# A change to a kernel

A Trainium2 kernel in Tile for eight cores. Each change is traced through the code before it is run; then its result is given, and at the end why.

## The inputs

From the reference program:

~~~python
D_MODEL = 1024
BATCH = 1
SEQ = 1024
DEPTH = 1
N_ATTN_HEADS = 8
HEAD_DIM = 64
ATTN_WIDTH = N_ATTN_HEADS * HEAD_DIM
N_CONV_GROUPS = 8
CONV_GROUP_DIM = 64
CONV_WIDTH = N_CONV_GROUPS * CONV_GROUP_DIM
CONV_KSIZE = 3
D_FF = 2816
Q_BLOCK = 128
N_SUBLAYERS = 3
N_MOD = 3
EPS = 1e-6
FFN_RES_WEIGHT = 0.5
MIX_IN_WIDTH = 3 * CONV_WIDTH + 3 * ATTN_WIDTH + 2 * D_MODEL
kernel_name = "hybrid_shortconv_stickbreaking_macaron_block"
_drawn_inputs = setup_float32
def setup_float32(seed: int = 0) -> dict:
    key = jax.random.key(0)
    ks = jax.random.split(key, 24)
    f32 = jnp.float32
    L, D = DEPTH, D_MODEL
    def nrm(k, shape, s):
        return jax.random.normal(k, shape, f32) * s
    return {
        "x": nrm(ks[0], (BATCH, SEQ, D), 1.0),
        "c": nrm(ks[1], (BATCH, D), 1.0),
        "w_ada": nrm(ks[2], (L, D, N_SUBLAYERS * N_MOD * D), 0.5 * D ** -0.5),
        "b_ada": nrm(ks[3], (L, N_SUBLAYERS * N_MOD * D), 0.02),
        "norm1_g": 1.0 + nrm(ks[4], (L, D), 0.02),
        "ffn1_w_gu": nrm(ks[5], (L, D, 2 * D_FF), D ** -0.5),
        "ffn1_w_down": nrm(ks[6], (L, D_FF, D), D_FF ** -0.5),
        "norm2_g": 1.0 + nrm(ks[7], (L, D), 0.02),
        "w_mix_in": nrm(ks[8], (L, D, MIX_IN_WIDTH), D ** -0.5),
        "b_merge": nrm(ks[9], (L, 2, D), 0.02),
        "conv_w": nrm(ks[10], (L, CONV_KSIZE, CONV_WIDTH), CONV_KSIZE ** -0.5),
        "w_conv_out": nrm(ks[11], (L, CONV_WIDTH, D), CONV_WIDTH ** -0.5),
        "w_attn_out": nrm(ks[12], (L, ATTN_WIDTH, D), ATTN_WIDTH ** -0.5),
        "w_out": nrm(ks[13], (L, D, D), D ** -0.5),
        "norm3_g": 1.0 + nrm(ks[14], (L, D), 0.02),
        "ffn2_w_gu": nrm(ks[15], (L, D, 2 * D_FF), D ** -0.5),
        "ffn2_w_down": nrm(ks[16], (L, D_FF, D), D_FF ** -0.5),
        "final_g": 1.0 + nrm(ks[17], (D,), 0.02),
    }
def setup_float32(seed=0):
    import zlib
    import numpy as np
    out = dict(_drawn_inputs(seed))
    spreads = {}
    factors = {'norm1_g': 8.0,
     'norm2_g': 7.217,
     'b_merge': 8.0,
     'norm3_g': 64.0,
     'final_g': 8.093,
     'w_attn_out': 3.04}
    for name, (base, spread) in spreads.items():
        noise = np.random.default_rng([zlib.crc32(name.encode()), seed]).standard_normal(out[name].shape)
        drawn = base * np.exp(spread * noise) if base else spread * noise
        out[name] = __import__('jax').numpy.asarray(drawn.astype(out[name].dtype))
    for name, factor in factors.items():
        out[name] = (out[name] * factor).astype(out[name].dtype)
    return out
def setup_inputs():
    return {k: jnp.asarray(v).astype(jnp.bfloat16) for k, v in setup_float32(0).items()}
~~~

## The kernel

This version passes the check below. Parts that the changes do not touch are left out, as marked.

~~~python
import contextlib
import itertools
import concourse.bass as bass
import concourse.tile as tile
from concourse import mybir
BF = mybir.dt.bfloat16
F32 = mybir.dt.float32
ALU = mybir.AluOpType
AF = mybir.ActivationFunctionType
AX = mybir.AxisListType
GROUPS = [list(range(8))]
ALL = ("core_a", "core_b", "hbm")
P = 128
H = 64
EPS = 1e-6
HS = 2816 // 8
HT = ((0, 128), (128, 128), (256, 96))
NEG = -1.0e30
def input_shard_spec():
    return {
        "x": (None, ALL, None),
        "c": (None, ALL),
        "w_ada": (None, ALL, None),
        "ffn1_w_down": (None, ALL, None),
        "ffn2_w_down": (None, ALL, None),
    }
def kernel(tc, ins, outs):
    nc = tc.nc
    pid = nc.sync.partition_id()
    pidv = nc.vector.partition_id()
    pidg = nc.gpsimd.partition_id()
    paced = []
    def load(out, in_, depth=0, eng=None, after=None):
        i = (eng or nc.sync).dma_start(out=out, in_=in_)
        prev = [after] if after is not None else []
        if depth:
            if len(paced) >= depth:
                prev.append(paced[-depth])
            paced.append(i)
        for p in prev:
            tc.add_manual_dep(i.ins, p.ins.name,
                              mybir.DependencyInfo(mybir.DependencyClass.Sync, mybir.DependencyReason.DATA),
                              reason="pace weight loads")
        return i
    with (
        tc.sbuf_pool(name="wp", bufs=1) as wp,
        tc.sbuf_pool(name="ap", bufs=1) as ap,
# ... lines 48 to 52 left out
    ):
# ... lines 54 to 56 left out
        def exchange(name, dst, sems, hold=None):
            if hold is not None:
                tc.hold_ready_signals(GROUPS, sent_by[hold].ins, stream=name)
            with tc.collective(replica_groups=GROUPS, shared_outs=[d[:] for d in dst], sems=sems, stream=name) as cc:
                with tc.issue_after(sent_by[order[-1]].ins) if order else contextlib.nullcontext():
                    yield cc
            sent_by[name] = cc.last_trigger
            order.append(name)
        def b1(name, shape=None, dt=F32):
            return pb.tile(shape or [P, 512], dt, name=name, tag="b1")
        def b2(name):
            return pa.tile([P, 1024], F32, name=name, tag="b2")
        xr = ap.tile([P, 1024], BF, name="xr", tag="t0")
        for c in range(2):
            load(xr[:, c * 512:(c + 1) * 512], ins["x"][0, :, c * 512:(c + 1) * 512])
        craw = ap.tile([P, 1], BF, name="craw")
        load(craw[:], ins["c"][0, :].rearrange("(p o) -> p o", o=1), eng=nc.scalar)
        wada = wp.tile([P, 9216], BF, name="wada", tag="Wg")
        load(wada[:, 0:2048], ins["w_ada"][0, :, 0:2048])
        vec = ap.tile([P, P], BF, name="vec")
        load(vec[0:72, :], ins["b_ada"][0, :].rearrange("(j p) -> j p", p=P))
        for i, nm in enumerate(("norm1_g", "norm2_g", "norm3_g")):
            load(vec[72 + 8 * i:80 + 8 * i, :], ins[nm][0, :].rearrange("(j p) -> j p", p=P))
        load(vec[96:112, :], ins["b_merge"][0, :, :].rearrange("t (j p) -> (t j) p", p=P), eng=nc.gpsimd)
        load(vec[112:124, :], ins["conv_w"][0, :, :].rearrange("t (j p) -> (t j) p", p=P), eng=nc.gpsimd)
        fgr = ap.tile([8, P], BF, name="fgr")
        load(fgr[:], ins["final_g"][:].rearrange("(j p) -> j p", p=P), eng=nc.gpsimd)
        def load_gu(nm, tag, depth=0):
            w = wp.tile([P, 8, 2, HS], BF, name=nm + "_s", tag=tag)
            src = ins[nm][0, :, :].rearrange("(k p) (g n) -> p k g n", p=P, g=2)
            for k in range(8):
                load(w[:, k, :, :], src[:, k, :, bass.ds(pid * HS, HS)], depth)
            return w
        def load_dn(nm, tag, depth=0, after=None):
            w = wp.tile([P, 3, 1024], BF, name=nm + "_s", tag=tag)
            src = ins[nm][0, :, :]
            for t in range(2):
                load(w[:, t, :], src[t * P:(t + 1) * P, :], depth, after=after if t == 0 else None)
            load(w[0:96, 2, :], src[256:352, :], depth)
            return w
        D = 3
        wgu1 = load_gu("ffn1_w_gu", "wgu1")
        wd1 = load_dn("ffn1_w_down", "wd1", D)
        for i in range(2048, 9216, 1024):
            load(wada[:, i:i + 1024], ins["w_ada"][0, :, i:i + 1024], D)
        ident = ap.tile([P, P], BF, name="ident")
        nc.gpsimd.memset(ident[:], 0.0)
        nc.gpsimd.affine_select(out=ident[:], in_=ident[:], pattern=[[-1, P]], compare_op=ALU.not_equal,
                                fill=1.0, base=0, channel_multiplier=1)
        nhalf = ap.tile([P, 1], F32, name="nhalf")
        nc.vector.memset(nhalf[:], -0.5)
        epst = ap.tile([P, 1], F32, name="epst")
        nc.vector.memset(epst[:], EPS)
        ones = ap.tile([P, P], BF, name="ones")
        nc.vector.memset(ones[:], 1.0)
        neg1 = ap.tile([P, P], BF, name="neg1")
        nc.vector.memset(neg1[:], -1.0)
        zer = ap.tile([P, P], BF, name="zer")
        nc.vector.memset(zer[:], 0.0)
        hsel = ap.tile([P, 2], F32, name="hsel")
        nc.vector.memset(hsel[:], 0.0)
        nc.vector.memset(hsel[0:64, 0:1], 1.0)
        nc.vector.memset(hsel[64:128, 1:2], 1.0)
        hmask = ap.tile([P, 1], F32, name="hmask")
        nc.vector.tensor_copy(hmask[:], hsel[:, bass.ds(pidv % 2, 1)])
        halo = ap.tile([P, 9, 8], F32, name="halo")
        nc.vector.memset(halo[:, 0, :], 0.0)
        tri = ap.tile([P, P], BF, name="tri")
        nc.gpsimd.affine_select(out=tri[:], in_=neg1[:], pattern=[[-1, P]], compare_op=ALU.is_gt,
                                fill=0.0, base=0, channel_multiplier=1)
        maskn = ap.tile([P, P], BF, name="maskn")
        nc.gpsimd.affine_select(out=maskn[:], in_=zer[:], pattern=[[1, P]], compare_op=ALU.is_gt,
                                fill=NEG, base=0, channel_multiplier=-1)
        scr = ap.tile([P, 1], F32, name="scr")
        def warm(n, bank=b1):
            ps = bank("warm")
            for i in range(n):
                nc.tensor.matmul(ps[:, 0:512].rearrange("p (a b) -> p a b", a=4), lhsT=zer[:],
                                 rhs=zer[:].unsqueeze(1).broadcast_to([P, 4, P]), start=True, stop=True)
        vecT = ap.tile([P, 124], F32, name="vecT")
        mod = ap.tile([P, 72], F32, name="mod")
        def ada_mm(lo, hi, tag):
            ps = b1("psada" + tag)
            for j in range(lo, hi):
                nc.tensor.matmul(ps[:, 2 * (j - lo):2 * (j - lo) + 2], lhsT=wada[:, j * P:(j + 1) * P], rhs=chl[:],
                                 start=True, stop=True)
            return lo, hi, tag, ps
        def ada_send(lo, hi, tag, ps, hold=None):
            n = hi - lo
            mine = ap.tile([P, n], F32, name="mine" + tag)
            mr = nc.vector.tensor_reduce(mine[:], ps[:, 0:2 * n].rearrange("p (n t) -> p n t", t=2), AX.X, ALU.add)
            every = ap.tile([P, 8, n], F32, name="every" + tag)
            with exchange("ada" + tag, [every], 1, hold) as cc:
                recv = cc.sems[0]
                inc = cc.remote_dma_broadcast_einops(every[:], mine[:], remote_sem=recv, repeat="R p f -> S p R f")
                cc.wait_inc(recv, inc, acquire=[every[:]])
            return lo, hi, every, mr
        def ada_sum(lo, hi, every, sent):
            red = ap.tile([P, hi - lo], F32, name="red%d" % lo)
            nc.vector.tensor_reduce(red[:], every[:].rearrange("p r f -> p f r"), AX.X, ALU.add)
            nc.vector.tensor_tensor(mod[:, lo:hi], red[:], vecT[:, lo:hi], ALU.add)
        def gscale(i):
            gs = ap.tile([P, 8], F32, name="gs%d" % i)
            nc.vector.scalar_tensor_tensor(gs[:], in0=mod[:, 24 * i + 8:24 * i + 16], scalar=1.0,
                                           in1=vecT[:, 72 + 8 * i:80 + 8 * i], op0=ALU.add, op1=ALU.mult)
            return gs
        def gate_half(i):
            gh = ap.tile([P, 8], F32, name="gh%d" % i)
            nc.vector.tensor_scalar(gh[:], mod[:, 24 * i + 16:24 * i + 24], 0.5, None, ALU.mult)
            return gh
        nc.scalar.activation(scr[:], epst[:], AF.Silu)
        junk = sp.tile([P, 1024], BF, name="junk", tag="w2", bufs=2)
        ssq = ap.tile([P, 5], F32, name="ssq")
        nc.vector.memset(ssq[:, 4:5], 1024 * EPS)
        cact = ap.tile([P, 1], F32, name="cact")
        for c in range(2):
            a, b, e = 512 * c, 512 * c + 256, 512 * c + 512
            nc.vector.tensor_tensor_reduce(junk[:, a:b], xr[:, a:b], xr[:, a:b], 1.0, 0.0, ALU.mult, ALU.add, ssq[:, 2 * c:2 * c + 1])
            nc.scalar.activation(junk[:, b:e], xr[:, b:e], AF.Square, accum_out=ssq[:, 2 * c + 1:2 * c + 2])
            if c == 0:
                nc.scalar.activation(cact[:], craw[:], AF.Silu)
        inv1 = ap.tile([P, 2], F32, name="inv1")
        nc.vector.tensor_reduce(inv1[:, 0:1], ssq[:], AX.X, ALU.add)
        nc.gpsimd.tensor_tensor(inv1[:, 1:2], inv1[:, 0:1], nhalf[:], ALU.pow)
        warm(8)
        chl = ap.tile([P, 2], BF, name="chl")
        nc.vector.tensor_copy(chl[:, 0:1], cact[:])
        nc.vector.tensor_tensor(chl[:, 1:2], cact[:], chl[:, 0:1], ALU.subtract)
        ada_a = ada_mm(0, 16, "a")
        xn = ap.tile([P, 1024], BF, name="xn", tag="t1")
        nc.vector.tensor_scalar(xn[:], xr[:], inv1[:, 1:2], 32.0, ALU.mult, ALU.mult)
        ada_a = ada_send(*ada_a)
        xnT = ap.tile([P, 8, P], BF, name="xnT", tag="t2")
        xnf = xnT[:].rearrange("p a b -> p (a b)")
        for c in range(2):
            pst = b1("pst", [P, 512], BF)
            for d in range(4):
                nc.tensor.transpose(pst[:, d * P:(d + 1) * P], xn[:, (4 * c + d) * P:(4 * c + d + 1) * P], ident[:])
            (nc.vector.tensor_copy, nc.scalar.copy)[c](xnf[:, c * 512:(c + 1) * 512], pst[:])
        psv = b1("psv", [P, P], BF)
        nc.tensor.transpose(psv[:, 0:124], vec[0:124, :], ident[0:124, 0:124])
        nc.vector.tensor_copy(vecT[:], psv[:, 0:124])
        xT = ap.tile([P, 8, P], BF, name="xT")
        pst2 = b1("pst2", [P, 1024], BF)
        for d in range(8):
            nc.tensor.transpose(pst2[:, d * P:(d + 1) * P], xr[:, d * P:(d + 1) * P], ident[:])
        nc.scalar.copy(xT[:].rearrange("p a b -> p (a b)"), pst2[:])
        psf = b1("psf", [P, 8], BF)
        nc.tensor.transpose(psf[:], fgr[:], ident[0:8, 0:8])
        ada_sum(*ada_a)
        gs1 = gscale(0)
        fgT = ap.tile([P, 8], F32, name="fgT")
        nc.vector.tensor_copy(fgT[:], psf[:])
        warm(4)
        def gather(src, dst, n, chunks, name, hold=None):
            m = 8 // chunks
            with exchange(name, [dst[:, n, :, :, :]], chunks, hold) as cc:
                incs = []
                for i in range(chunks):
                    s = slice(i * m, (i + 1) * m)
                    incs.append(cc.remote_dma_broadcast_einops(
                        dst[:, n, s, :, :], src[:, s, n * H:(n + 1) * H], remote_sem=cc.sems[i],
                        repeat="R p k f -> S p k R f"))
                for i in range(chunks):
                    cc.wait_inc(cc.sems[i], incs[i], acquire=[dst[:, n, i * m:(i + 1) * m, :, :]])
        xna = ap.tile([P, 2, 8, 8, H], BF, name="xna", tag="A2")
        gather(xnT, xna, 0, 4, "xg0")
        scp = ap.tile([P, 1], F32, name="scp")
        with tc.issue_after(sent_by["xg0"].ins):
            nc.gpsimd.tensor_copy(scp[:], hsel[:, bass.ds(pidg % 2, 1)])
        def mod1(n, k):
            v = xna[:, n, k, :, :].rearrange("p r f -> p (r f)")
            nc.vector.tensor_scalar(v, v, gs1[:, k:k + 1], mod[:, k:k + 1], ALU.mult, ALU.add)
        def table(func, after):
            nc.scalar.activation(scr[0:after.shape[0], :], after, func, scale=0.0, bias=epst[0:after.shape[0], :])
        def rows(n):
            return slice(n * H, (n + 1) * H)
        def cols(v, m, f):
            return v.unsqueeze(2).broadcast_to([P, m, f])
        def gate_up(u, wgu, hT, n, t, hooks={}, split=1, bias=None):
            h0, hn = HT[t]
            pg, pu = b1("pg"), b1("pu")
            for g, ps in ((0, pg), (1, pu)):
                for k in range(8):
                    nc.tensor.matmul(ps[0:hn, :], lhsT=wgu[:, k, g, h0:h0 + hn],
                                     rhs=u[:, n, k, :, :].rearrange("p r f -> p (r f)"), start=k == 0, stop=k == 7)
                    if (g, k) in hooks:
                        hooks[g, k]()
            silu_mul(hT, n, t, pg, pu, bias, split)
        def silu_mul(hT, n, t, pg, pu, bias=None, split=1, inv=None, between=None):
            hn = HT[t][1]
            sg = sp.tile([P, 1024], F32, name="sg", tag="spf", bufs=2)
# ... lines 249 to 253 left out
            for q in range(split):
                def part(v):
                    return v.rearrange("p (r f) -> p r f", f=H)[:, :, q * f:(q + 1) * f]
# ... lines 257 to 260 left out
                else:
# ... lines 262 to 264 left out
                    nc.vector.scalar_tensor_tensor(o, in0=u, scalar=bias[0:hn, 2 * t + 1:2 * t + 2], in1=s,
                                                   op0=ALU.add, op1=ALU.mult)
        def gate_up_first(u, wgu, hT, ready):
            ps = [[b1("pg"), b1("pu")] for t in range(2)]
            for k in range(8):
                ready(k)
                for t in range(2):
                    for g in range(2):
                        nc.tensor.matmul(ps[t][g][:], lhsT=wgu[:, k, g, t * P:(t + 1) * P],
                                         rhs=u[:, 0, k, :, :].rearrange("p r f -> p (r f)"), start=k == 0, stop=k == 7)
            for t in range(2):
                silu_mul(hT, 0, t, *ps[t])
        def gate_up_scaled(u, wgu, hT, t, bias, inv, hook=None, between=None):
            ps = [b1("pg"), b1("pu")]
            for k in range(8):
                for g in range(2):
                    nc.tensor.matmul(ps[g][:], lhsT=wgu[:, k, g, t * P:(t + 1) * P],
                                     rhs=u[:, 0, k, :, :].rearrange("p r f -> p (r f)"), start=k == 0, stop=k == 7)
                if hook is not None:
                    hook(k)
            silu_mul(hT, 0, t, *ps, bias=bias, inv=inv, between=between)
        def gate_up_rows(u, wgu, hT, n, between=None, scale=None):
            hr = sp.tile([P, 4, 96], BF, name="hr", tag="part", bufs=8)
            sg = sp.tile([P, 4, 96], F32, name="sg", tag="spf", bufs=2)
            for i in (0, 2):
                ps = pa.tile([P, 2, 256], F32, name="pgr", tag="b2")
                for b in range(2):
                    for k in range(8):
                        nc.tensor.matmul(ps[:, b, 0:192].rearrange("p (g n) -> p g n", g=2),
                                         lhsT=u[:, n, k, 2 * (i + b):2 * (i + b) + 2, :].rearrange("p r f -> p (r f)"),
                                         rhs=wgu[:, k, :, 256:352], start=k == 0, stop=k == 7)
                if scale is not None:
                    if i == 0:
                        w = sp.tile([P, 4, 192], F32, name="gw", tag="spf", bufs=2)
                    for b in range(2):
                        nc.vector.scalar_tensor_tensor(w[:, i + b, :], in0=ps[:, b, 0:192], scalar=scale[0][:, i + b:i + b + 1],
                                                       in1=scale[1][:], op0=ALU.mult, op1=ALU.add)
                    ps = w[:, i:i + 2, :]
                nc.scalar.activation(sg[:, i:i + 2, :], ps[:, :, 0:96], AF.Silu)
                if scale is None:
                    nc.vector.tensor_tensor(hr[:, i:i + 2, :], ps[:, :, 96:192], sg[:, i:i + 2, :], ALU.mult)
                if between is not None and i == 0:
                    between()
            if scale is not None:
                for i in (0, 2):
                    nc.vector.tensor_tensor(hr[:, i:i + 2, :], w[:, i:i + 2, 96:192], sg[:, i:i + 2, :], ALU.mult)
            def turn():
                pt = pa.tile([P, 512], BF, name="ptr", tag="b2")
                for b in range(4):
                    nc.tensor.transpose(pt[0:96, b * P:(b + 1) * P], hr[:, b, :], ident[:])
                nc.vector.tensor_copy(hT[0:96, 2, n, :], pt[0:96, :])
            return turn
        def down(hT, wd, rv, n, name, hold, hooks={}, f=H):
            copies = []
            with exchange(name, [rv], 48 if name == "d10" else 8, hold) as cc:
                incs = []
                pds = {}
                def mm(d, ts):
                    if d not in pds:
                        pds[d] = b1("pd", [P, 8, f])
                    for t in ts:
                        hn = HT[t][1]
                        nc.tensor.matmul(pds[d][:], lhsT=wd[0:hn, t, d * P:(d + 1) * P], rhs=hT[0:hn, t, n, :].rearrange("p (r f) -> p r f", f=H)[:, :, 0:f],
                                         start=t == 0, stop=t == 2)
# ... lines 329 to 332 left out
                for d in range(8):
                    mm(d, (2,) if d < 4 else (0, 1, 2))
                    pd = pds[d]
                    part = sp.tile([P, 8, f], BF, name="part", tag="part", bufs=8)
# ... lines 337 to 344 left out
        def residual(rs, rv, h, hprev, gh, sq, ds):
            f = rs.stop - rs.start
            def add(d, ysum):
                nc.vector.scalar_tensor_tensor(h[:, d, rs], in0=ysum[:], scalar=gh[:, d:d + 1],
                                               in1=hprev[:, d, rs], op0=ALU.mult, op1=ALU.add)
                if d % 2 and sq is not None:
                    nc.scalar.activation(sq[:, d - 1:d + 1, 0:f], h[:, d - 1:d + 1, rs], AF.Square)
            last = None
            for d in ds:
                ysum = sp.tile([P, f], F32, name="ysum", tag="ysum", bufs=3)
# ... lines 355 to 359 left out
        def residual_pe(n, recv, h, hprev, gh, sq, d0):
            ys = b1("ys", [P, 2, H])
            for d in range(2):
                for i in range(8):
                    nc.tensor.matmul(ys[:, d, :], lhsT=ident[:], rhs=recv[:, n, d0 + d, i, :], start=i == 0, stop=i == 7)
            def rest():
                for d in range(2):
                    nc.vector.scalar_tensor_tensor(h[:, d0 + d, rows(n)], in0=ys[:, d, :], scalar=gh[:, d0 + d:d0 + d + 1],
                                                   in1=hprev[:, d0 + d, rows(n)], op0=ALU.mult, op1=ALU.add)
                nc.scalar.activation(sq[:, d0:d0 + 2, :], h[:, d0:d0 + 2, rows(n)], AF.Square)
            return rest
        def new_sq():
            return sp.tile([P, 8, H], BF, name="sq", tag="sq", bufs=2)
        def scaled(h, gs, rs):
            f = rs.stop - rs.start
            t = sp.tile([P, 8, f], F32, name="hn", tag="w2", bufs=2)
            nc.vector.tensor_tensor(t[:], h[:, :, rs], cols(gs[:], 8, f), ALU.mult)
            return t
        def inverse_rms(sq, inv, rs, after=None):
            f = rs.stop - rs.start
            pss = b2("pss")
            for d in range(8):
                nc.tensor.matmul(pss[:, 0:f], lhsT=ones[:], rhs=sq[:, d, :], start=d == 0, stop=d == 7)
            rt = sp.tile([P, H], F32, name="rt", tag="rt", bufs=2)
            nc.scalar.activation(rt[:, 0:f], pss[:, 0:f], AF.Sqrt, scale=1.0 / 1024, bias=epst[:])
            if after is not None:
                table(after, rt[:, 0:1])
            nc.vector.reciprocal(inv[:, rs], rt[:, 0:f])
        def modulated(n, t, inv, i, u, m=4, eng=None):
            eng = eng or nc.vector
            ws = []
            for c in range(0, 8, m):
                w = u[:, c:c + m, rows(n)]
                if i is not None:
                    w = sp.tile([P, m, H], F32, name="mw", tag="ccs", bufs=2)[:]
                eng.tensor_tensor(w, t[:, c:c + m, :], inv[:, rows(n)].unsqueeze(1).broadcast_to([P, m, H]), ALU.mult)
                ws.append(w)
            for c in range(0, 8, m):
                if i is not None:
                    eng.tensor_tensor(u[:, c:c + m, rows(n)], ws[c // m],
                                            cols(mod[:, 24 * i + c:24 * i + c + m], m, H), ALU.add)
        h1 = ap.tile([P, 8, P], F32, name="h1", tag="hA")
        u2 = ap.tile([P, 8, P], BF, name="u2", tag="umod")
        inv2 = ap.tile([P, P], F32, name="inv2")
        hT1 = ap.tile([P, 3, 2, 512], BF, name="hT1", tag="hT")
        recv1 = ap.tile([P, 2, 8, 8, H], BF, name="recv1", tag="A4")
        gate_up_first(xna, wgu1, hT1, lambda k: mod1(0, k))
        turn = gate_up_rows(xna, wgu1, hT1, 0)
        hold = nc.gpsimd.tensor_copy(scp[0:96, :], wd1[0:96, 2, 1023:1024])
        with tc.issue_after(hold.ins):
            gather(xnT, xna, 1, 4, "xg1", "xg0")
        down(hT1, wd1, recv1[:, 0, :, :, :], 0, "d10", "xg0", {"pre": turn})
        for k in range(8):
            mod1(1, k)
        ada_b = ada_send(*ada_mm(16, 72, "b"), hold="xg0")
        sent = ada_b[3]
        ada_sum(*ada_b)
        gh1, gh2, gh3 = gate_half(0), gate_half(1), gate_half(2)
        gs2, gs3 = gscale(1), gscale(2)
        shl = ap.tile([P, 8, 2], BF, name="shl")
        nc.vector.tensor_copy(shl[:, :, 0], mod[:, 48:56])
        nc.vector.tensor_tensor(shl[:, :, 1], mod[:, 48:56], shl[:, :, 0], ALU.subtract)
        sq = new_sq()
        def residual_first(lo, hi):
            return lambda: residual(rows(0), recv1[:, 0, :, :, :], h1, xT, gh1, None, range(lo, hi))
        def square_first(lo, hi):
            for d in range(lo, hi, 2):
                nc.scalar.activation(sq[:, d:d + 2, :], h1[:, d:d + 2, rows(0)], AF.Square)
        def last_first():
            residual_first(7, 8)()
            nc.vector.tensor_tensor(hs[:], h1[:, :, rows(0)], cols(gs2[:], 8, H), ALU.mult)
        hs = sp.tile([P, 8, H], F32, name="hn", tag="w2", bufs=2)
        gate_up(xna, wgu1, hT1, 1, 0, hooks={(1, 7): residual_first(0, 4)})
        gate_up(xna, wgu1, hT1, 1, 1, hooks={(1, 7): residual_first(4, 6)})
        square_first(0, 6)
        residual_first(6, 7)()
        turn = gate_up_rows(xna, wgu1, hT1, 1, last_first)
        square_first(6, 8)
        table(AF.Sqrt, hT1[0:96, 1, 1, 0:1])
        def norm2_first():
            turn()
            inverse_rms(sq, inv2, rows(0))
            modulated(0, hs, inv2, 1, u2)
        copies = down(hT1, wd1, recv1[:, 1, :, :, :], 1, "d11", "adab", {"pre": norm2_first})
        wmi = ins["w_mix_in"][0, :, :].rearrange("(k p) n -> p k n", p=P)
        wcv = wp.tile([P, 8, 1536], BF, name="wcv", tag="Wconv")
        for k in range(8):
            load(wcv[:, k, :], wmi[:, k, 0:1536], 2 if k < 3 else D, after=sent if k == 1 else None)
        wqk = wp.tile([P, 8, 1024], BF, name="wqk", tag="Wqkv_a")
        for k in range(8):
            load(wqk[:, k, :], wmi[:, k, 1536:2560], D)
        wv = wp.tile([P, 8, 512], BF, name="wv", tag="Wqkv_b")
        for k in range(0, 8, 2):
            load(wv[:, k:k + 2, :], wmi[:, k:k + 2, 2560:3072], 2 if k < 4 else D, after=copies[7] if k == 2 else None)
        wgt = wp.tile([P, 8, 2048], BF, name="wgt", tag="Wg")
# ... lines 455 to 458 left out
        def column(ps, w, c0, c, n):
            for k in range(8):
                nc.tensor.matmul(ps[:, c, :], lhsT=w[:, k, c0 + c * P:c0 + (c + 1) * P],
                                 rhs=u2[:, k, rows(n)], start=k == 0, stop=k == 7)
        vc = ap.tile([P, 4, P + 2], F32, name="vc")
        cbs = ap.tile([P, 4, P], F32, name="cbs")
        def conv_steps(n):
# ... lines 466 to 468 left out
            ccs = sp.tile([P, 4, H], F32, name="ccs", tag="ccs", bufs=2)
            nc.scalar.copy(ccs[:], pcc[:, 0:4, :])
            yield lambda: nc.vector.tensor_tensor(vc[:, :, 2 + n * H:2 + (n + 1) * H], pcc[:, 4:8, :], ccs[:], ALU.mult)
            pcb = b1("pcb", [P, 4, H])
            for c in range(4):
# ... lines 474 to 477 left out
        th = ap.tile([P, 16, P], F32, name="th")
        def gate_steps(g):
            for n in range(2):
                pgt = b1("pgt", [P, 8, H])
                for c in range(8):
                    column(pgt, wgt, g * 1024, c, n)
                    if c == 7:
                        yield lambda n=n, pgt=pgt: nc.vector.tensor_tensor(
                            th[:, 8 * g:8 * g + 8, rows(n)], pgt[:], cols(vecT[:, 96 + 8 * g:104 + 8 * g], 8, H), ALU.add)
                    else:
                        yield
        def gate_tanh(gs, rs):
            t = th[:, gs, rs]
            nc.scalar.activation(t, t, AF.Tanh, scale=0.5)
        qks = ap.tile([P, 2, 4, 2, P], BF, name="qks", tag="hB")
        def qk_in(n):
            ps = [b1("pqk", [P, 4, H]) for g in range(2)]
            for g in (1, 0):
                for c in range(4):
                    column(ps[g], wqk, 512 * g, c, n)
                    yield
            nc.scalar.copy(qks[:, 1, :, :, rows(n)], ps[1][:].unsqueeze(2).broadcast_to([P, 4, 2, H]))
            nc.vector.tensor_copy(qks[:, 0, :, :, rows(n)], ps[0][:].unsqueeze(2).broadcast_to([P, 4, 2, H]))
        def step(g, n):
            for _ in range(n):
                next(g, None)
# ... lines 504 to 525 left out
        vs = ap.tile([P, 8, 64], BF, name="vs")
        vsc = nc.vector.tensor_copy(vs[:].rearrange("p a b -> p (a b)"), pv[:])
        qt = ap.tile([P, 8, P], BF, name="qt", tag="t0")
        kt = ap.tile([P, 8, P], BF, name="kt", tag="t1")
        vh = ap.tile([P, 8, 64], BF, name="vh")
        with exchange("qkv", [qt, kt, vh], 3, "d10") as cc:
            incs = []
            for i, (dst, src) in enumerate(((kt, qks[:, 1, :, :, :]), (qt, qks[:, 0, :, :, :]), (vh, vs[:]))):
                s = src.rearrange("p c t f -> p (c t) f") if i < 2 else src
                incs.append(cc.remote_dma_broadcast_einops(dst[:], s, remote_sem=cc.sems[i], rearrange="R p S f -> S p R f"))
            for i, dst in enumerate((kt, qt, vh)):
                cc.wait_inc(cc.sems[i], incs[i], acquire=[dst[:]])
        woo = ap.tile([P, 2, 4, 1024], BF, name="woo", tag="A2")
        wco, wao = woo[:, 0, :, :], woo[:, 1, :, :]
        for w, nm in ((wco, "w_conv_out"), (wao, "w_attn_out")):
            src = ins[nm][0, :, :].rearrange("(k p) n -> p k n", p=P)
            for k in range(4):
                load(w[:, k, :], src[:, k, :], 4, after=vsc if (nm, k) == ("w_conv_out", 0) else None)
        wgu2 = load_gu("ffn2_w_gu", "Wqkv_a", 5)
        wout = [wp.tile([P, 4, 1024], BF, name="wout0", tag="wgu1"), wp.tile([P, 4, 1024], BF, name="wout1", tag="wd1")]
        src = ins["w_out"][0, :, :].rearrange("(k p) n -> p k n", p=P)
        for k in range(8):
            load(wout[k // 4][:, k % 4, :], src[:, k, :], 4)
        qf = qt[:].rearrange("p r f -> p (r f)")
        kz = ap.tile([P, 1024], BF, name="kz", tag="t2")
        nc.vector.tensor_scalar(kz[:], kt[:].rearrange("p r f -> p (r f)"), hmask[:, 0:1], None, ALU.mult)
        conv1 = conv_steps(1)
        next(conv1)()
        hal = ap.tile([P, 4, 2], F32, name="hal")
        nc.vector.tensor_copy(hal[:], vc[:, :, P:P + 2])
        with exchange("halo", [halo[:, 1:9, :]], 1, "d11") as cc:
            i0 = cc.remote_dma_broadcast_einops(halo[:, 1:9, :], hal[:].rearrange("p a b -> p (a b)"),
                                                remote_sem=cc.sems[0], repeat="R p f -> S p R f")
            cc.wait_inc(cc.sems[0], i0, acquire=[halo[:, 1:9, :]])
        vv = ap.tile([P, 8, 2, 64], BF, name="vv")
        for i in range(2):
            nc.vector.tensor_copy(vv[:, :, i, :], vh[:])
        def banks(lo):
            return [(a, b) for a, b in ((lo, 512), (max(lo, 512), 1024)) if a < b]
        def segs(lo):
            return [(lo, lo + P)] + banks(lo + P)
        tris = ap.tile([P, 8192], BF, name="tris", tag="A4")
        spo = [sum(1024 - i * P for i in range(j)) - j * P for j in range(8)]
        sao = [4608 + sum(896 - i * P for i in range(j)) - (j + 1) * P for j in range(7)]
        att = wp.tile([P, 4608 + 4 * 1024], BF, name="att", tag="Wconv")
        def spt(j, a, b):
            return tris[:, spo[j] + a:spo[j] + b]
        def sall(j, a, b):
            return tris[:, sao[j] + a:sao[j] + b]
        att67 = ap.tile([P, 384], BF, name="att67")
        def dt(j, a, b):
            if j > 5:
                o = (j - 6) * P - j * P + (j - 6) * P
                return att67[:, o + a:o + b]
            return att[:, spo[j] + a:spo[j] + b]
        fill = itertools.chain(conv1, gate_steps(0), gate_steps(1))
        late = []
        def gates(n):
            for _ in range(n):
                evac = next(fill, None)
                if evac is not None:
                    late.append(evac)
        def evacuate():
            while late:
                late.pop(0)()
        ct = [sp.tile([P, 4, P], F32, name="ct", tag="w2", bufs=2) for i in range(2)]
        yc = ap.tile([P, 4, P], BF, name="yc")
        def tap(i):
            w = vecT[:, 112 + 4 * i:116 + 4 * i].unsqueeze(2).broadcast_to([P, 4, P])
            return nc.gpsimd.tensor_tensor(ct[min(i, 1)][:], vc[:, :, i:P + i], w, ALU.mult)
        def first():
            nc.gpsimd.tensor_copy(vc[:, :, 0:2], halo[:, bass.ds(pidg, 1), :].rearrange("p o (a b) -> p (o a) b", a=4))
            return tap(0)
        def acc():
            return nc.gpsimd.tensor_tensor(ct[0][:], ct[0][:], ct[1][:], ALU.add)
        conv_ops = [first, lambda: tap(1), acc, lambda: tap(2), acc]
        conv_done = []
        def pool_after(cast):
            with tc.issue_after(cast.ins):
                conv_done.append(conv_ops.pop(0)())
        for j in range(7, -1, -1):
            lo = j * P
            ps = b2("pz")
            for a, b in segs(lo):
                diag = a == lo
                nc.tensor.matmul(ps[:, a:b], lhsT=kz[:, lo:lo + P], rhs=qf[:, a:b], start=True, stop=not diag)
                if diag:
                    nc.tensor.matmul(ps[:, a:b], lhsT=ident[:], rhs=maskn[:], start=False, stop=True)
            spf = sp.tile([P, 1024], F32, name="spf", tag="spf", bufs=2)
            nc.scalar.activation(spf[:, lo:1024], ps[:, lo:1024], AF.Softplus, scale=0.125)
            nc.vector.scalar_tensor_tensor(dt(j, lo, 1024), in0=ps[:, lo:1024], scalar=0.125, in1=spf[:, lo:1024],
                                           op0=ALU.mult, op1=ALU.subtract)
            evacuate()
            with tc.issue_after(conv_done[-1].ins) if conv_done else contextlib.nullcontext():
                cast = nc.gpsimd.tensor_copy(spt(j, lo, 1024), spf[:, lo:1024])
            if j > 1:
                nc.vector.tensor_copy(sall(j - 1, lo, lo + P), spt(j, lo, lo + P))
                if j < 7:
                    nc.vector.tensor_tensor(sall(j - 1, lo + P, 1024), sall(j, lo + P, 1024), spt(j, lo + P, 1024), ALU.add)
            elif j == 0:
                with tc.issue_after(cast.ins):
                    nc.gpsimd.tensor_copy(sall(0, P, 2 * P), spt(1, P, 2 * P))
                    cast = nc.gpsimd.tensor_tensor(sall(0, 2 * P, 1024), sall(1, 2 * P, 1024), spt(1, 2 * P, 1024), ALU.add)
            if j < 5:
                pool_after(cast)
            gates((2, 2, 2, 3, 5, 6, 4, 0)[7 - j])
        table(AF.Exp, spf[:, 0:1])
        po = [b1("po0"), b1("po1")]
        nc.tensor.matmul(po[0][:], lhsT=zer[:], rhs=qf[:, 0:512], start=True, stop=False)
        def shift_bias(ts, psb):
            for t in ts:
                h0, hn = HT[t]
                for g in range(2):
                    for k in range(8):
                        nc.tensor.matmul(psb[0:hn, 2 * t + g, :], lhsT=wgu2[:, k, g, h0:h0 + hn], rhs=shl[:, k, :],
                                         start=k == 0, stop=k == 7)
        walk = (4, 3, 2, 1, 0, 5, 6, 7)
        def exponent(i):
            j = walk[i]
            lo = j * P
            ps = b2("pe")
            for a, b in segs(lo):
                if a > lo:
                    nc.tensor.matmul(ps[:, a:b], lhsT=neg1[:], rhs=sall(j, a, b), start=True, stop=False)
                nc.tensor.matmul(ps[:, a:b], lhsT=tri[:], rhs=spt(j, a, b), start=a == lo, stop=True)
            at = att[:, 4608 + (i % 4) * 1024:5632 + (i % 4) * 1024]
            arg = sp.tile([P, 1024], F32, name="arg", tag="spf", bufs=2)
            nc.vector.tensor_tensor(arg[:, lo:1024], ps[:, lo:1024], dt(j, lo, 1024), ALU.add)
            nc.scalar.activation(at[:, lo:1024], arg[:, lo:1024], AF.Exp)
            return at
        def weighted(i, at):
            j = walk[i]
            for a, b in banks(j * P):
                n = a // 512
                nc.tensor.matmul(po[n][:, a - n * 512:b - n * 512], lhsT=vv[:, j, :, :].rearrange("p a b -> p (a b)"),
                                 rhs=at[:, a:b], start=(j, n) == (4, 1), stop=j == (0, 7)[n])
        ats = [exponent(0)]
        gate_tanh(slice(0, 8), rows(0))
        gates(5)
        ats.append(exponent(1))
        for i in range(2, 8):
            gates((1, 1, 1, 0, 1, 0)[i - 2])
            ats.append(exponent(i))
            if i > 2:
                weighted(i - 3, ats[i - 3])
            if i == 5:
                evacuate()
        gates(1)
        weighted(5, ats[5])
        weighted(6, ats[6])
        with tc.issue_after(conv_done[-1].ins):
            nc.gpsimd.tensor_tensor(yc[:], cbs[:], ct[0][:], ALU.mult)
        def outproj(w, y, n, d0, name):
            ps = b1(name, [P, 4, H])
            for d in range(4):
                for k in range(4):
                    nc.tensor.matmul(ps[:, d, :], lhsT=w[:, k, (d0 + d) * P:(d0 + d + 1) * P], rhs=y[:, k, rows(n)],
                                     start=k == 0, stop=k == 3)
            return ps
        def gated(g, d0, ps, n):
            t = th[:, 8 * g + d0:8 * g + d0 + 4, rows(n)]
            nc.vector.scalar_tensor_tensor(t, in0=t, scalar=1.0, in1=ps[:], op0=ALU.add, op1=ALU.mult)
        def conv_out(n):
            for d0 in (0, 4):
                gated(0, d0, outproj(wco, yc, n, d0, "pya"), n)
        os_ = ap.tile([P, 8, P], BF, name="os_", tag="t2")
        of = os_[:].rearrange("p a b -> p (a b)")
        nc.scalar.copy(of[:, 0:512], po[0][:])
        gate_tanh(slice(0, 8), rows(1))
        gate_tanh(slice(8, 16), rows(0))
        weighted(7, ats[7])
        nc.vector.tensor_copy(of[:, 512:1024], po[1][:])
        og = ap.tile([P, 8, P], BF, name="og", tag="t0")
        with exchange("og", [og], 1) as cc:
            i0 = cc.remote_dma_broadcast_einops(og[:], os_[:], remote_sem=cc.sems[0], rearrange="R p S f -> S p R f")
            cc.wait_inc(cc.sems[0], i0, acquire=[og[:]])
        og2 = ap.tile([P, 4, P], BF, name="og2")
        ogv = og[:].rearrange("p (a t) f -> p a t f", t=2)
        conv_out(0)
        gates(5)
        evacuate()
        gate_tanh(slice(8, 16), rows(1))
        conv_out(1)
        nc.vector.tensor_copy(og2[0:64, :, :], ogv[0:64, :, 0, :])
        i = nc.vector.tensor_copy(og2[64:128, :, :], ogv[64:128, :, 1, :])
        wd2 = load_dn("ffn2_w_down", "Wqkv_b", 4, i)
        bias3 = ap.tile([P, 6], F32, name="bias3")
        psb = pa.tile([P, 6, 2], F32, name="psb", tag="b2")
        shift_bias(range(3), psb)
        h2 = ap.tile([P, 8, P], F32, name="h2", tag="hB")
        inv3 = ap.tile([P, P], F32, name="inv3")
        u3 = ap.tile([P, 8, P], BF, name="u3", tag="t0")
        u3a = wp.tile([P, 2, 8, 8, H], BF, name="u3a", tag="Wconv")
        mg = ap.tile([P, 8, P], BF, name="mg", tag="t1")
        def merged(n, d0):
            gated(1, d0, outproj(wao, og2, n, d0, "pyb"), n)
            (nc.vector, nc.gpsimd)[n].tensor_tensor(mg[:, d0:d0 + 4, rows(n)], th[:, d0:d0 + 4, rows(n)], th[:, 8 + d0:12 + d0, rows(n)], ALU.add)
        hs1 = sp.tile([P, 8, H], F32, name="hn", tag="w2", bufs=2)
        inva = ap.tile([P, 8, H], F32, name="inva", tag="t2")
        sqs = [new_sq() for n in range(2)]
        def mixed(n, d0):
            pw = b1("pw", [P, 4, H])
            for d in range(d0, d0 + 4):
                for k in range(8):
                    nc.tensor.matmul(pw[:, d - d0, :], lhsT=wout[k // 4][:, k % 4, d * P:(d + 1) * P],
                                     rhs=mg[:, k, rows(n)], start=k == 0, stop=k == 7)
            hd = h2[:, d0:d0 + 4, rows(n)]
            def rest():
                w = sp.tile([P, 4, H], F32, name="rw", tag="ccs", bufs=2)
                nc.vector.tensor_tensor(w[:], pw[:], cols(gh2[:, d0:d0 + 4], 4, H), ALU.mult)
                nc.vector.tensor_tensor(hd, w[:], h1[:, d0:d0 + 4, rows(n)], ALU.add)
                nc.scalar.activation(sqs[n][:, d0:d0 + 4, :], hd, AF.Square)
            def scale():
                o = u3[:, d0:d0 + 4, rows(0)] if n == 0 else hs1[:, d0:d0 + 4, :]
                nc.vector.tensor_tensor(o, hd, cols(gs3[:, d0:d0 + 4], 4, H), ALU.mult)
# ... lines 741 to 753 left out
        inverse_rms(sqs[0], inv3, rows(0))
        with exchange("inv", [inva], 1, "og") as cc:
            i0 = cc.remote_dma_broadcast_einops(inva[:], inv3[:, rows(0)], remote_sem=cc.sems[0], repeat="R p f -> S p R f")
            cc.wait_inc(cc.sems[0], i0, acquire=[inva[:]])
# ... lines 758 to 761 left out
        hT2 = ap.tile([P, 3, 2, 512], BF, name="hT2", tag="hT")
        recv2 = ap.tile([P, 2, 8, 8, H], BF, name="recv2", tag="A4")
        h3 = ap.tile([P, 8, P], F32, name="h3", tag="hA")
        inv4 = ap.tile([P, P], F32, name="inv4")
        oT = ap.tile([P, 8, P], BF, name="oT", tag="t2")
        oall = [wp.tile([H, 8, 1024], BF, name="oall0", tag="Wg"), wp.tile([40, 8, 1024], BF, name="oall1", tag="Wconv"),
                wp.tile([24, 8, 1024], BF, name="oall2", tag="Wqkv_a")]
        outv = outs[0][0, :, :].rearrange("(r p) d -> p r d", p=P)
        late_out = []
        def write_out(i, sq, rs, after=None, mid=None):
            f = rs.stop - rs.start
            nc.vector.tensor_tensor(oT[:, :, rs], h3[:, :, rs], cols(fgT[:], 8, f), ALU.mult)
            pss = b2("pso")
            for d in range(8):
                nc.tensor.matmul(pss[0:f, 0:1], lhsT=sq[:, d, 0:f], rhs=ones[:, 0:1], start=d == 0, stop=d == 7)
            rt = sp.tile([P, H], F32, name="rt", tag="rt", bufs=2)
# ... lines 778 to 783 left out
            def send():
                orow = sp.tile([H, 1024], BF, name="orow", tag="w2", bufs=2)
                for c in range(2):
# ... lines 787 to 791 left out
                    else:
                        nc.scalar.activation(orow[0:f, 512:1024], pt[0:f, :], AF.Copy, scale=rt[0:f, 1:2])
                with exchange("out%d" % i, [oall[i]], 1, "d21a" if i else "ug1") as cc:
                    i0 = cc.remote_dma_broadcast_einops(oall[i][:], orow[0:f, :], remote_sem=cc.sems[0], repeat="R p f -> S p R f")
                    cc.wait_inc(cc.sems[0], i0, acquire=[oall[i][:]])
                if i == 0:
                    nc.sync.dma_start(out=outv[0:H // 2], in_=oall[0][0:H // 2])
                    late_out.append(lambda after: load(outv[H // 2:H], oall[0][H // 2:H], after=after))
                else:
                    nc.sync.dma_start(out=outv[rs], in_=oall[i][:])
# ... lines 802 to 807 left out
        def down_last(name):
            with exchange(name, [rb], 4, "ug1") as cc:
                incs = []
                for c in range(4):
# ... lines 812 to 819 left out
                    part = sp.tile([P, 8, 2, F1], BF, name="part", tag="part", bufs=8)
# ... lines 821 to 827 left out
        def reduce_few(rs, d0, m, part, sq):
            f = rs.stop - rs.start
            ys = b1("ys", [P, m, f])
            part(ys)
            def rest():
                w = sp.tile([P, m, f], F32, name="rw", tag="ccs", bufs=2)
                nc.vector.tensor_tensor(w[:], ys[:], cols(gh3[:, d0:d0 + m], m, f), ALU.mult)
                nc.vector.tensor_tensor(h3[:, d0:d0 + m, rs], w[:], h2[:, d0:d0 + m, rs], ALU.add)
                nc.scalar.activation(sq[:, d0:d0 + m, 0:f], h3[:, d0:d0 + m, rs], AF.Square)
            return rest
        def part0(ys):
            for d in range(2):
                for i in range(8):
                    nc.tensor.matmul(ys[:, d, :], lhsT=ident[:], rhs=ra[:, 6 + d, i, :], start=i == 0, stop=i == 7)
        def part1(c0):
            def run(ys):
                for c in range(2):
                    for i in range(8):
                        nc.tensor.matmul(ys[:, 2 * c:2 * c + 2, :].rearrange("p a b -> p (a b)"), lhsT=ident[:],
                                         rhs=rb[:, c0 + c, i, :, :].rearrange("p e f -> p (e f)"), start=i == 0, stop=i == 7)
            return run
        def norm3_rest(k):
            if k != 5:
                return
            inverse_rms(sqs[1], inv3, rows(1), AF.Silu)
            modulated(1, hs1, inv3, 2, u3, eng=nc.gpsimd)
            gather(u3, u3a, 1, 4, "ug1", "og")
        invc = ap.tile([P, 4], F32, name="invc")
        brow = sp.tile([P, 192], F32, name="brow", tag="ccs", bufs=2)
        bhl = ap.tile([96, 2, 2], BF, name="bhl")
        invr = inva[:].rearrange("p r f -> p (r f)")
        def row_scales():
            w = sp.tile([P, 4, P], F32, name="dg", tag="w2", bufs=2)
            nc.vector.tensor_tensor(w[:], invr.rearrange("p (b f) -> p b f", b=4), ident[:].unsqueeze(1).broadcast_to([P, 4, P]), ALU.mult)
            nc.vector.tensor_reduce(invc[:], w[:], AX.X, ALU.add)
        nc.vector.tensor_copy(bhl[:, :, 0], bias3[0:96, 4:6])
        nc.vector.tensor_tensor(bhl[:, :, 1], bias3[0:96, 4:6], bhl[:, :, 0], ALU.subtract)
        bl = sp.tile([96, 4, P], BF, name="bl", tag="part", bufs=8)
# ... lines 866 to 879 left out
        emits = []
        gate_up(u3a, wgu2, hT2, 1, 1, {(0, 3): lambda: emits.append(write_out(0, sq, rows(0), AF.Silu)),
                                       (1, 4): lambda: emits[0]()})
        turn = gate_up_rows(u3a, wgu2, hT2, 1)
        table(AF.Sqrt, hT2[0:96, 1, 1, 0:1])
# ... lines 885 to 896 left out
~~~

## The check

Each version is built for the chip and then run in the instruction-level simulator with its race detector on. The run must end, and the outputs must be finite and agree with the reference within bounds. A version can fail by a data race, a semaphore race, a deadlock, NaN or inf, wrong values, a read of memory that it has not written, or a refusal by the build. The simulator fills memory that was never written with NaN and refuses most reads of bytes that still belong to an earlier tile. Tile gives a tile its slot at its first write; tiles of one tag take their slots in the order in which the code first writes them, while other ready work may be reordered; a deadlock over slots is found when the kernel is built.

## Change 1, to the kernel above

~~~diff
--- before.py
+++ after.py
@@ -121,12 +121,6 @@
         nc.vector.tensor_copy(hmask[:], hsel[:, bass.ds(pidv % 2, 1)])
         halo = ap.tile([P, 9, 8], F32, name="halo")
         nc.vector.memset(halo[:, 0, :], 0.0)
-        tri = ap.tile([P, P], BF, name="tri")
-        nc.gpsimd.affine_select(out=tri[:], in_=neg1[:], pattern=[[-1, P]], compare_op=ALU.is_gt,
-                                fill=0.0, base=0, channel_multiplier=1)
-        maskn = ap.tile([P, P], BF, name="maskn")
-        nc.gpsimd.affine_select(out=maskn[:], in_=zer[:], pattern=[[1, P]], compare_op=ALU.is_gt,
-                                fill=NEG, base=0, channel_multiplier=-1)
         scr = ap.tile([P, 1], F32, name="scr")
         def warm(n, bank=b1):
             ps = bank("warm")
@@ -177,7 +171,14 @@
                 nc.scalar.activation(cact[:], craw[:], AF.Silu)
         inv1 = ap.tile([P, 2], F32, name="inv1")
         nc.vector.tensor_reduce(inv1[:, 0:1], ssq[:], AX.X, ALU.add)
-        nc.gpsimd.tensor_tensor(inv1[:, 1:2], inv1[:, 0:1], nhalf[:], ALU.pow)
+        i = nc.gpsimd.tensor_tensor(inv1[:, 1:2], inv1[:, 0:1], nhalf[:], ALU.pow)
+        tri = ap.tile([P, P], BF, name="tri")
+        maskn = ap.tile([P, P], BF, name="maskn")
+        with tc.issue_after(i.ins):
+            nc.gpsimd.affine_select(out=tri[:], in_=neg1[:], pattern=[[-1, P]], compare_op=ALU.is_gt,
+                                    fill=0.0, base=0, channel_multiplier=1)
+            nc.gpsimd.affine_select(out=maskn[:], in_=zer[:], pattern=[[1, P]], compare_op=ALU.is_gt,
+                                    fill=NEG, base=0, channel_multiplier=-1)
         warm(8)
         chl = ap.tile([P, 2], BF, name="chl")
         nc.vector.tensor_copy(chl[:, 0:1], cact[:])
@@ -205,8 +206,6 @@
         nc.tensor.transpose(psf[:], fgr[:], ident[0:8, 0:8])
         ada_sum(*ada_a)
         gs1 = gscale(0)
-        fgT = ap.tile([P, 8], F32, name="fgT")
-        nc.vector.tensor_copy(fgT[:], psf[:])
         warm(4)
         def gather(src, dst, n, chunks, name, hold=None):
             m = 8 // chunks
@@ -404,6 +403,8 @@
         hT1 = ap.tile([P, 3, 2, 512], BF, name="hT1", tag="hT")
         recv1 = ap.tile([P, 2, 8, 8, H], BF, name="recv1", tag="A4")
         gate_up_first(xna, wgu1, hT1, lambda k: mod1(0, k))
+        fgT = ap.tile([P, 8], F32, name="fgT")
+        nc.vector.tensor_copy(fgT[:], psf[:])
         turn = gate_up_rows(xna, wgu1, hT1, 0)
         hold = nc.gpsimd.tensor_copy(scp[0:96, :], wd1[0:96, 2, 1023:1024])
         with tc.issue_after(hold.ins):
@@ -558,8 +559,6 @@
                                                 remote_sem=cc.sems[0], repeat="R p f -> S p R f")
             cc.wait_inc(cc.sems[0], i0, acquire=[halo[:, 1:9, :]])
         vv = ap.tile([P, 8, 2, 64], BF, name="vv")
-        for i in range(2):
-            nc.vector.tensor_copy(vv[:, :, i, :], vh[:])
         def banks(lo):
             return [(a, b) for a, b in ((lo, 512), (max(lo, 512), 1024)) if a < b]
         def segs(lo):
@@ -628,7 +627,10 @@
                     cast = nc.gpsimd.tensor_tensor(sall(0, 2 * P, 1024), sall(1, 2 * P, 1024), spt(1, 2 * P, 1024), ALU.add)
             if j < 5:
                 pool_after(cast)
-            gates((2, 2, 2, 3, 5, 6, 4, 0)[7 - j])
+            if j == 4:
+                for i in range(2):
+                    nc.vector.tensor_copy(vv[:, :, i, :], vh[:])
+            gates((2, 2, 2, 3, 5, 6, 4, 1)[7 - j])
         table(AF.Exp, spf[:, 0:1])
         po = [b1("po0"), b1("po1")]
         nc.tensor.matmul(po[0][:], lhsT=zer[:], rhs=qf[:, 0:512], start=True, stop=False)
@@ -670,7 +672,7 @@
                 weighted(i - 3, ats[i - 3])
             if i == 5:
                 evacuate()
-        gates(1)
+        gates(2)
         weighted(5, ats[5])
         weighted(6, ats[6])
         with tc.issue_after(conv_done[-1].ins):
@@ -702,7 +704,6 @@
         og2 = ap.tile([P, 4, P], BF, name="og2")
         ogv = og[:].rearrange("p (a t) f -> p a t f", t=2)
         conv_out(0)
-        gates(5)
         evacuate()
         gate_tanh(slice(8, 16), rows(1))
         conv_out(1)
~~~

### Trace

1. The hunks, in order.
   - (a) The tiles `tri` and `maskn` and their two `affine_select` writes leave the constant section.
   - (b) The `pow` result is bound to `i`. `tri` and `maskn` are created after it, and their writes are traced under `tc.issue_after(i.ins)` on GpSimd. `ap` tags `tri` and `maskn` keep shape [128,128] bf16.
   - (c) and (d) The `fgT` tile and its copy from `psf` (PSUM, tag `b1`) move from before `warm(4)` to after `gate_up_first`.
   - (e) and (f) The two VectorE copies `vh` to `vv` move into the `j` loop, at `j == 4`. The last entry of the `gates` tuple goes from 0 to 1.
   - (g) `gates(1)` after the exponent loop becomes `gates(2)`.
   - (h) `gates(5)` after `conv_out(0)` is removed.

2. Hunks (a) and (b): who writes and who reads `tri` and `maskn`? `neg1` and `zer` are written by `nc.vector.memset` far above, before the new site. The first reader of `maskn` is the matmul `lhsT=ident[:], rhs=maskn[:]` at `j = 7`. The first reader of `tri` is in `exponent(0)`. Both are traced much later, under the same names. Each `affine_select` has SBUF input and output, so GpSimd's lack of a PSUM port does not matter.

3. Could the new edge close a cycle? `i.ins` is the `pow`, which reads `inv1[:, 0:1]` and `nhalf`. That column comes from `ssq`, which needs `xr`, `epst`-style constants and the two activations. None of these reads `tri` or `maskn`, and `ident` is written by an earlier GpSimd pair. The edge only puts the two selects behind the `pow` on one engine. The Trainium skill warns that consecutive Pool instructions are not a barrier between Q7 cores, but neither select reads what the `pow` writes, and their readers on TensorE are data dependences that get waits. No cycle, no lost wait.

4. Does rebinding `i` disturb a closure? `tap(i)`, `gscale(i)`, `exponent(i)`, `weighted(i, at)` and `write_out(i, ...)` take it as a parameter; `load` has its own `i`. The new inner `for i in range(2)` at `j == 4` is in a loop body where `j` is the only live index. The later `wd2 = load_dn(..., 4, i)` takes the `i` bound on the line just above it. Nothing reads a stale value.

5. Hunks (c) and (d): `psf` now lives longer. `b1` tiles in first-write order from there are `psf`, `warm`, then `pg`, `pu`, `pg`, `pu` of `gate_up_first`. The pool sizes are in lines 48 to 52, left out. PSUM has 8 banks; a `b2` tile of 1024 fp32 takes two. `gate_up_first` holds four `b1` banks at once, so `pb` has at least four slots. The tight case is four.

6. With four slots, is there a slot deadlock? `warm` has no reader and its slot is free after its four matmuls. `psf` holds one slot, and the first three of `pg`, `pu`, `pg` take the other three. The last `pu`, first written at `k = 0, t = 1, g = 1`, waits until `psf` is released, which needs `nc.vector.tensor_copy(fgT[:], psf[:])`. That copy is traced after both `silu_mul` calls, and those need all eight `k` of their banks. If VectorE had to follow trace order, the chain would be: last `pu` waits for the copy, the copy sits behind `silu_mul`, `silu_mul` waits for matmuls that may sit behind the last `pu`.

7. Does anything force that order? The copy depends only on `psf`'s transpose, which depends on `fgr`, loaded at the start, and on `ident`. Its output `fgT` has its own tag in a `bufs=1` pool with no earlier holder. No `issue_after` or manual dependence names it. First writes within one tag keep code order; other ready work may be reordered where nothing pins its order, and this copy is ready as soon as `psf` is written, while the multiplications of `silu_mul` are not ready. So the copy can be placed while TensorE is held up, `psf` is released, and the last `pu` proceeds. The `mod1` operations ahead of it wait for `xg0`, which does not depend on `psf` or on any bank of `gate_up_first`. The circle opens there; with more than four slots it never arises.

8. `fgT`'s reader: `write_out` uses `cols(fgT[:], 8, f)`, traced far below the new copy. The copy reads `psf` before any successor can take its bank, by the release rule. VectorE reading one PSUM input, bf16 at an aligned address, into fp32 SBUF is legal and unchanged.

9. Hunk (e): `vv` is read only in `weighted`, first at `i = 3` of the exponent loop. The copies are now traced at `j = 4` of the earlier loop, so they precede every reader. They read `vh`, whose wait is `cc.wait_inc(cc.sems[i], incs[i], acquire=[dst[:]])` in the `qkv` exchange. `vh` has its own tag, so no later tile or incoming exchange takes its bytes. Both halves `vv[:, :, 0, :]` and `vv[:, :, 1, :]` are still written.

10. Hunks (f), (g) and (h): is the fill generator still exhausted? `gate_steps(g)` yields 8 steps for each of two `n`, so 16, and both groups make 32. `conv_steps` is partly left out. `next(conv1)()` consumes its first, callable yield; what remains is the `pcb` loop over four columns. One yield per column makes four, giving 36 in total; one yield for the whole loop makes 33.

11. Old counts: the tuple sums to 24, `gates(5)` gives 29, the exponent loop adds 1+1+1+0+1+0 = 4 for 33, `gates(1)` gives 34, and the removed `gates(5)` gives 39, an excess. New counts: 25, 30, 34, then `gates(2)` gives 36. Is 36 enough? It equals 4 + 32 exactly, so the last column and its evacuating lambda (step 36) are produced. The margin is zero, and the four rests on an unseen body; a fifth yield there would leave `th` rows unwritten.

12. Evacuation order with 36 steps. The gate ends are at steps 12, 20, 28 and 36. The cumulative counts in the `j` loop are 2, 4, 6, 9, 14, 20, 24, 25. Step 12 falls at `j = 3` and is evacuated at `j = 2`; step 20 falls at `j = 2` and is evacuated at `j = 1`. Both precede `gate_tanh(slice(0, 8), ...)`. Step 28 falls in `gates(5)` (26 to 30) and is evacuated at `i == 5`, before `gate_tanh(slice(8, 16), rows(0))`. Step 36 is appended in `gates(2)` and popped by the kept `evacuate()` after `conv_out(0)`, before `gate_tanh(slice(8, 16), rows(1))`.

13. Banks during this: first writes run `pgt` (g=1, n=0) at step 21, `po0`, `pgt` (g=1, n=1) at step 29, `po1` at `weighted(0, ...)`. Old and new both reach step 29 inside `gates(5)` and step 21 at `j = 1`, so the order and the peak of four are the same. `pya` in `conv_out(0)` finds slots once `po0` and `po1` are copied, neither copy needing `pya`. Each `column` group opens and closes before the next in its bank, so a `start` clears no open group; `po` accumulates in other banks.

14. Weighing. The riskiest access is the late read of `psf`, closed by the copy's readiness independent of `silu_mul`. Second is the zero-margin count of 36, which the printed column loops support. If either broke, the slot deadlock would be met first, at the build, and the read of unwritten `th` rows after it. No printed line makes either happen, so the forecast is that the version passes.

Verdict before the run: it passes the check (chance of passing: 86 in 100).

### Result

The version deadlocked.

~~~text
concourse.bass_interp.DeadlockException: Deadlock detected!
Tile pu_298 (needed by I-303, InstMatmult from kernel.py::272) is waiting for a slot of tag 'b1' of pool 'pb' (bufs=4); all of that tag's slots are held by pg_295, pg_297, psf_264, pu_296.
If the tiles on a line above must be live at the same time, raise bufs= for their tag or give some of them another tag.
Core 0, ins I-305, InstMatmult from kernel.py::272 deadlocked waiting for instruction I-303, InstMatmult from kernel.py::272 to start in instruction I-305
Core 0, ins I-306, InstMatmult from kernel.py::272 deadlocked waiting for instruction I-305, InstMatmult from kernel.py::272 to start in instruction I-306
Core 0, ins I-312, InstMatmult from kernel.py::272 deadlocked waiting for instruction I-307, InstMatmult from kernels/tile_own_3
~~~

## Trying a fix

Step 6 of the trace found this: with `bufs=4`, `psf_264`, `pg_295`, `pu_296` and `pg_297` hold every `b1` slot when I-303 needs `pu_298`. The moved `fgT` copy sets it off. The copy must be traced before `gate_up_first`, which still leaves it behind the `xg0` gather.

~~~diff
--- before.py
+++ after.py
@@ -403,7 +403,7 @@
         hT1 = ap.tile([P, 3, 2, 512], BF, name="hT1", tag="hT")
         recv1 = ap.tile([P, 2, 8, 8, H], BF, name="recv1", tag="A4")
-        gate_up_first(xna, wgu1, hT1, lambda k: mod1(0, k))
         fgT = ap.tile([P, 8], F32, name="fgT")
         nc.vector.tensor_copy(fgT[:], psf[:])
+        gate_up_first(xna, wgu1, hT1, lambda k: mod1(0, k))
         turn = gate_up_rows(xna, wgu1, hT1, 0)
         hold = nc.gpsimd.tensor_copy(scp[0:96, :], wd1[0:96, 2, 1023:1024])
~~~

The copy now needs only the `psf` transpose, so its bank is free before the fourth bank of `gate_up_first` is written. No tile or byte is added. Later, `pgt`, its successor, `po0` and `po1` fill exactly four slots, as before. The fill count of 36 has no margin and likely matches the left-out column loop of `conv_steps`; if that loop yields five times, `th` stays partly unwritten. That is the main remaining risk. Chance of passing: 87 in 100.

The patched version passed the check.

The run confirms that the slot ring is gone; it was not run on a chip. The patch cures the fault for the check and gives up only the copy's place after `gate_up_first`. "The copy now needs only the `psf` transpose" names nothing new: its inputs are the same as before the patch, and only its place in code order differs. "The copy must be traced before `gate_up_first`" is too strong: inside it, before the fourth bank's first write, would also do. The forecast's four yields guess at left-out lines of `conv_steps`; no run tested the fill hunks alone.

## Why change 1 failed

Tile releases a slot only after its tile's last accessor, and with VectorE (DVE) listed in this kernel's `tc.manual_schedule` a reader that is ready early gets no place ahead of work that stands before it in code order. The message shows `psf` still holding its slot; that the unnamed copy stood behind the evacuations in `silu_mul` is likely, since that body is partly left out. Before the change, the copy's place before `warm(4)` protected these lines.

On a chip. The build stops while the instructions are being ordered, so no program exists and nothing reaches a chip.

The trace in hindsight. Step 7 went wrong. Step 6 had written out the ring, and step 7 dissolved it with "So the copy can be placed while TensorE is held up". A permission to reorder ready work, which VectorE does not have under this kernel's `tc.manual_schedule`, was taken as a guarantee that a later-traced copy would be pulled past `silu_mul`. Two claims of step 14 fall with it: that the late read is "closed by the copy's readiness independent of `silu_mul`", and "No printed line makes either happen".

Steps 10 to 12 recount correctly: 4 + 32 = 36 steps, and 25, 30, 34, 36 pulled, with the four yields of the partly left-out `conv_steps` body still an assumption. The second worry, that zero margin, is also present in the patched version, which keeps those hunks; the check found nothing there.

To carry over. When a change moves the last reader of a pooled tile later, count at each first write of its tag in between the tiles of that tag still live, those opened earlier included. If they and the new tile exceed `bufs`, trace the reader before that first write, or give the tag more slots or the tile another tag where the memory allows; do not rely on the reader being ready early.
